# A change to a kernel

A Trainium2 kernel in Tile. Each change is traced through the code before it is run; then its result is given, and at the end why.

## The inputs

From the reference program:

~~~python
D_MODEL = 1024
BATCH = 1
SEQ = 512
DEPTH = 1
HEAD_DIM = 128
DN_HEADS = D_MODEL // 256
DN_WIDTH = DN_HEADS * HEAD_DIM
CONV_WIDTH = 4
CHUNK = 64
SWA_GROUPS = ((128, 1), (512, 4), (2048, 16))
N_GROUPS = 3
SWA_HEADS = D_MODEL // 256
SWA_WIDTH = SWA_HEADS * HEAD_DIM
ROPE_DIM = HEAD_DIM // 4
ROPE_THETA = 500000.0
N_BRANCHES = 2
EPS = 1e-6
NEG_INF = -1e30
IN_SIZES = (3 * DN_WIDTH, DN_WIDTH, DN_HEADS, DN_HEADS,
            N_GROUPS * SWA_WIDTH, N_GROUPS * SWA_WIDTH, N_GROUPS * SWA_WIDTH, SWA_WIDTH,
            N_BRANCHES * D_MODEL)
IN_COLS = sum(IN_SIZES)
DEPTH_2 = 2
N_MEM = 256
GRID_W = 64
Q_BLOCK = 128
NEG_INF_2 = -1e30
D_FF = 2816
MLA_HEADS = 8
MLA_Q_LORA = 256
MLA_KV_LORA = 128
MLA_NOPE = 64
MLA_ROPE = 32
MLA_QK = MLA_NOPE + MLA_ROPE
MLA_V = 64
ROPE_THETA_2 = 10000.0
SWA_HEADS_2 = 4
SWA_KV_HEADS = 2
SWA_GROUP = SWA_HEADS_2 // SWA_KV_HEADS
SWA_DH = 64
SWA_WINDOW = 128
NA_HEADS = 4
NA_DH = 64
NA_KR = 8
NA_KC = 16
MEM_HEADS = 4
def setup_inputs(seed=0):
    out = dict(first_inputs(seed))
    for name, value in second_inputs(seed + 1).items():
        if name != "x":
            out[name + "_2"] = value
    return out
def setup_inputs(seed=0):
    import zlib
    import numpy as np
    out = dict(_drawn_inputs(seed))
    spreads = {}
    factors = {'norm_w': 3.901,
     'dn_dt_bias': 8.0,
     'dn_norm_w': 5.719,
     'q_norm_w': 8.0,
     'k_norm_w': 8.0,
     'ffn1_norm_2': 4.515,
     'mla_q_norm_2': 6.844,
     'mla_kv_norm_2': 3.129,
     'mla_q_gain_2': 6.515,
     'mla_k_gain_2': 6.236,
     'swa_q_gain_2': 8.0,
     'swa_k_gain_2': 8.0,
     'swa_sink_2': 6.525,
     'na_q_gain_2': 8.0,
     'na_k_gain_2': 8.0,
     'mem_norm_x_2': 8.0,
     'mem_norm_m_2': 8.0,
     'mem_q_gain_2': 8.0,
     'mem_k_gain_2': 8.0,
     'ffn2_norm_2': 7.004}
    for name, (base, spread) in spreads.items():
        noise = np.random.default_rng([zlib.crc32(name.encode()), seed]).standard_normal(out[name].shape)
        drawn = base * np.exp(spread * noise) if base else spread * noise
        out[name] = __import__('jax').numpy.asarray(drawn.astype(out[name].dtype))
    for name, factor in factors.items():
        out[name] = (out[name] * factor).astype(out[name].dtype)
    return out
~~~

## The kernel

This version passes the check below. Parts that the changes do not touch are left out, as marked.

~~~python
from contextlib import ExitStack
import numpy as np
import concourse.bass as bass
import concourse.tile as tile
from concourse import mybir
F32 = mybir.dt.float32
F32R = mybir.dt.float32r
BF16 = mybir.dt.bfloat16
AF = mybir.ActivationFunctionType
OP = mybir.AluOpType
AX = mybir.AxisListType
T = 512
D = 1024
KD = D // 128
L2 = 2
FF = 2816
NFF = FF // 128
HFF = NFF // 2
EPS = 1e-6
NEG = -1e30
CH = 2176
def _cols(v, n):
    return np.ascontiguousarray(v.reshape(n, 128).T)
def _ktile(w):
    k, c = w.shape
    return np.ascontiguousarray(w.reshape(k // 128, 128, c).transpose(1, 0, 2)).reshape(128, -1)
def _chunks(w, width):
    return np.stack([_ktile(w[:, i:i + width]) for i in range(0, w.shape[1], width)])
class Packer:
    def __init__(self):
        self.parts, self.at, self.n = [], {}, 0
    def add(self, name, a):
        a = np.asarray(a, np.float32).reshape(128, -1)
        self.at[name] = (self.n, a.shape[1])
        self.parts.append(a)
        self.n += a.shape[1]
    def array(self):
        return np.ascontiguousarray(np.concatenate(self.parts, axis=1))
def _rows(v):
    v = np.asarray(v, np.float32).reshape(1, -1)
    return np.broadcast_to(v, (128, v.shape[1]))
def _rope_tables(theta):
    inv = np.float32(1) / (np.float32(theta) ** (np.arange(0, 32, 2, dtype=np.float32) / np.float32(32)))
    if theta == 500000.0:
        inv = np.float32(theta) ** (-np.arange(0, 32, 2, dtype=np.float32) / np.float32(32))
    ang = np.arange(T, dtype=np.float32)[:, None] * inv[None, :]
    return np.cos(ang).astype(np.float32), np.sin(ang).astype(np.float32)
def _masks_first():
    l = np.arange(128)[:, None]
# ... lines 50 to 52 left out
    for delta in (3, 2, 1, 0, -1, -2, -3):
# ... lines 54 to 57 left out
        else:
            ok = (df >= 1) & (df <= 32)
        parts.append(ok)
    parts.append(df >= 0)
    parts.append((df >= 0) & (df % 4 == 0))
    return np.where(np.stack(parts, 1), np.float32(0), np.float32(NEG)).reshape(128, -1)
def _masks_inverse():
    a = np.arange(128)
    same = (a[:, None] // 64) == (a[None, :] // 64)
    parts = [np.where(same & (a[:, None] <= a[None, :]), 0.0, NEG)]
    for b in (1, 2, 4, 8, 16, 32):
        m = ((a[:, None] // (2 * b)) == (a[None, :] // (2 * b))) & (a[:, None] // b > a[None, :] // b)
        parts.append(np.where(m, -1.0, 0.0))
        if b == 1:
            parts.append(np.where(m.T, -1.0, 0.0))
    return np.stack(parts, 1).reshape(128, 1024)
MASKS = {"maskT": 0, "M1": 1, "M1T": 2, "M2": 3, "M4": 4, "M8": 5, "M16": 6, "M32": 7}
def _bias_swa():
    q = np.arange(128)[:, None, None]
    h = np.arange(4)[None, :, None]
    k = np.arange(384)[None, None, :] - 128
    dist = np.abs(q - k)
    slope = (2.0 ** (-2.0 * (h + 1))).astype(np.float32)
    return np.where(dist <= 128, -slope * dist.astype(np.float32), np.float32(NEG)).astype(np.float32).reshape(128, -1)
# ... lines 82 to 95 left out
def prep(I):
    I = {k: np.asarray(v) for k, v in I.items()}
    A = {}
# ... lines 99 to 105 left out
    for l in range(L2):
# ... lines 107 to 110 left out
        for n, d in (("mla", 64), ("swa", 64), ("na", 64), ("mem", 64)):
            for s in "qk":
                g = I[f"{n}_{s}_gain_2"][l]
                if n == "mla":
# ... lines 115 to 126 left out
    p.add("alog", _rows(np.tile(I["dn_a_log"][0], 4)))
    p.add("dt", _rows(np.tile(I["dn_dt_bias"][0], 4)))
# ... lines 129 to 135 left out
    A["cb"] = _masks_inverse()
    p.add("mask", _masks_first())
    c, s = _rope_tables(500000.0)
    cc = np.concatenate([c, c], 1).reshape(128, 4, 32)
    ss = np.concatenate([-s, s], 1).reshape(128, 4, 32)
    p.add("cos", cc)
    p.add("sin", ss)
    A["c1"] = p.array()
    P1 = p
    p = Packer()
    p.add("swab", _bias_swa())
    c, s = _rope_tables(10000.0)
    p.add("cos", np.concatenate([c, c], 1).reshape(4, 128, 32).transpose(1, 0, 2))
    p.add("sin", np.concatenate([-s, s], 1).reshape(4, 128, 32).transpose(1, 0, 2))
    A["c2"] = p.array()
    P2 = p
    w = I["w_in"][0]
    ba = np.zeros((D, 128), np.float32)
    ba[:, :8] = w[:, 2048:2056]
    A["w_ba"] = _ktile(ba)
    A["w_qkv"] = _chunks(w[:, :1536], 256)
    A["w_dnz"] = _chunks(w[:, 1536:2048], 256)
    o = 2056
    sw = w[:, o:o + 4608].reshape(D, 3, 3, 4, 128).transpose(0, 3, 1, 2, 4).reshape(D, 4608)
    A["w_swa"] = _chunks(sw, 256)
    o += 4608
    A["w_swz"] = _chunks(w[:, o:o + 512], 256)
    o += 512
    A["w_gate"] = _chunks(w[:, o:o + 2048], 256)
    A["w_bdn"] = _chunks(I["w_branch_dn"][0], 512)
    A["w_bsw"] = _chunks(I["w_branch_swa"][0], 512)
    A["w_out"] = _chunks(I["w_out"][0], 256)
    for l in range(L2):
        for n in ("ffn1", "ffn2"):
            w = I[f"{n}_w_in_2"][l]
            w = np.concatenate([w[:, :FF].reshape(D, NFF, 128), w[:, FF:].reshape(D, NFF, 128)], axis=2).reshape(D, -1)
            A[f"{n}_a{l}"] = _chunks(w, 256)
            w = I[f"{n}_w_out_2"][l]
            A[f"{n}_b{l}"] = np.concatenate([_chunks(w[:FF // 2], 128), _chunks(w[FF // 2:], 128)])
        w = I["w_mix_in_2"][l]
        A[f"mixq{l}"] = _ktile(w[:, :256])
        A[f"mixkv{l}"] = _ktile(w[:, 256:384])
        sq = w[:, 416:672].reshape(D, 4, 64)[:, [0, 2, 1, 3]].reshape(D, 256)
        za = np.concatenate([w[:, 384:416], sq, w[:, 672:928]], axis=1)
        A[f"mixA{l}"] = _chunks(za, 272)
        A[f"mixN{l}"] = _chunks(w[:, 928:], 256)
        w = I["mla_w_uq_2"][l]
        A[f"uq{l}"] = np.stack([_ktile(w[:, :384]), _ktile(w[:, 384:])])
        A[f"ukv{l}"] = I["mla_w_ukv_2"][l].reshape(128, 2, 4, 2, 64).transpose(1, 0, 3, 2, 4).reshape(2, 128, 512)
        w = I["w_mix_out_2"][l]
        A[f"mixo_mla{l}"] = _chunks(w[:512], 256)
        A[f"mixo_swa{l}"] = _chunks(w[512:768], 512)
        A[f"mixo_na{l}"] = _chunks(w[768:], 512)
        A[f"memq{l}"] = _chunks(I["mem_w_q_2"][l], 256)
        A[f"memkv{l}"] = _chunks(I["mem_w_kv_2"][l], 256)
        A[f"memo{l}"] = _ktile(I["mem_w_o_2"][l])
        A[f"nab{l}"] = _bias_na(I["na_rel_bias_2"][l])
    A = {k: np.ascontiguousarray(v, np.float32) for k, v in A.items()}
    return A, (P0.at, P1.at, P2.at)
class Prog:
    def __init__(self, ctx, tc, A, at, O):
        self.tc, self.nc, self.A, self.at, self.O = tc, tc.nc, A, at, O
        P = lambda n, b, **k: ctx.enter_context(tc.tile_pool(name=n, bufs=b, **k))
# ... lines 199 to 207 left out
        PS = bass.MemoryType.PSUM
        self.q_acc = P("acc", 3, space=PS)
        self.q_s = P("ss", 2, space=PS)
        self.q_t = P("st", 3, space=PS)
        self.due, self.clock, self.bg = [], 0, []
        self.room(768, raw=3, k=1, p=3, pt=2)
    def room(self, width, **pools):
        if self.scope:
            self.scope.close()
        self.scope = self.ctx.enter_context(ExitStack())
        self.width = width
        for name, bufs in pools.items():
            setattr(self, f"p_{name}", self.scope.enter_context(self.tc.tile_pool(name=f"{name}{width}", bufs=bufs)))
    def start(self):
        self.cst = self.const("cst", self.at[0])
        self.ident = self.c("ident")
        self.ones = self.c("ones")
        self.half = self.p_c.tile([128, 1], F32, name="half")
        self.nc.vector.memset(self.half, -0.5)
    def later(self, n, fn, *a):
        self.due.append((self.clock + n, len(self.due), fn, a))
    def tick(self, steps=1):
        self.clock += 1
        while True:
            run = [d for d in self.due if d[0] <= self.clock]
            if not run:
                break
            d = min(run, key=lambda d: d[0])
            self.due.remove(d)
            d[2](*d[3])
        for _ in range(steps):
            self.step()
    def step(self):
        while self.bg:
            try:
                next(self.bg[0])
                return True
            except StopIteration:
                self.bg.pop(0)
        return False
    def flush(self):
        while self.due:
            self.tick(0)
        while self.step():
            pass
    def const(self, name, at, pool=None):
        n = self.A[name].shape[1]
        t = (pool or self.p_c).tile([128, n], F32, name=name, tag=name)
        self.nc.sync.dma_start(t, self.A[name])
        return t, at
    def c(self, name, src=None):
        t, at = src or self.cst
        o, n = at[name]
        return t[:, o:o + n]
    def b(self, dt=F32):
        return self.p_b.tile([128, 512], dt, name="b", tag="b")
    def p(self):
        return self.p_p.tile([128, self.width], F32, name="p", tag="p")
    def pt(self, dt=F32):
        return self.p_pt.tile([128, self.width], dt, name="pt", tag="pt")
    def x4(self, dt=F32R):
        return self.p_x.tile([128, 4, 512], dt, name="x", tag="x")
    def h(self, dt=F32):
        return self.p_h.tile([128, 4, 512], dt, name="h", tag="h")
    def acc(self):
        return self.q_acc.tile([128, 512], F32, name="acc", tag="acc")
    def ss(self):
        return self.q_s.tile([128, 512], F32, name="ss", tag="ss")
    def st(self):
        return self.q_t.tile([128, 512], F32, name="st", tag="st")
    def small(self, n=32):
        assert n <= 32
        return self.p_s.tile([128, 32], F32, name="s", tag="s", bufs=17)[:, :n]
    def chunk3(self, ap, k, parts=1, low=None):
        nc = self.nc
        low = low or nc.vector
        c = ap.shape[1] // k
        per = k if k * c <= CH // 2 else -(-k // 2)
        hi, lo = [], []
        for k0 in range(0, k, per):
            m = min(per, k - k0) * c
            h = self.p_w.tile([128, CH // 2], F32R, name="wh", tag="wh")
            l = self.p_w.tile([128, CH // 2], F32R, name="wl", tag="wl")
            r = self.p_raw.tile([128, CH // 2], F32, name="raw", tag="raw")
            nc.sync.dma_start(r[:, :m], ap[:, k0 * c:k0 * c + m])
            for i in range(parts):
                s = slice(i * m // parts, (i + 1) * m // parts)
                nc.scalar.activation(h[:, s], r[:, s], AF.Copy)
                low.tensor_tensor(l[:, s], r[:, s], h[:, s].bitcast(F32), op=OP.subtract)
            hi += [h[:, o:o + c] for o in range(0, m, c)]
            lo += [l[:, o:o + c] for o in range(0, m, c)]
        return hi, lo
    def split(self, src, hi, lo, scale=None):
        nc = self.nc
        if scale is None:
            nc.scalar.activation(hi, src, AF.Copy)
            nc.vector.tensor_tensor(lo, src, hi.bitcast(F32), op=OP.subtract)
        else:
            nc.scalar.activation(hi, src, AF.Copy, scale=scale)
            nc.vector.scalar_tensor_tensor(lo, src, scale, hi.bitcast(F32), op0=OP.mult, op1=OP.subtract)
    def gemm_f(self, ps, wh, wl, c0, c1, x, first=True, last=True):
        mm = self.nc.tensor.matmul
        n = len(x)
        for k, (xh, xl) in enumerate(x):
            a, b = wh[k][:, c0:c1], wl[k][:, c0:c1]
            mm(ps, a, xh, start=first and k == 0, stop=False)
            mm(ps, a, xl, start=False, stop=False)
            mm(ps, b, xh, start=False, stop=last and k == n - 1)
    def gemm_f2(self, pa, pb, wh, wl, c0, x, late=1):
        mm = self.nc.tensor.matmul
        n = len(x)
        for ks in (range(n - late), range(n - late, n)):
            for ps, c in ((pa, c0), (pb, c0 + 128)):
                for k in ks:
                    a, b = wh[k][:, c:c + 128], wl[k][:, c:c + 128]
                    mm(ps, a, x[k][0], start=k == 0, stop=False, skip_group_check=True)
                    mm(ps, a, x[k][1], start=False, stop=False, skip_group_check=True)
                    mm(ps, b, x[k][0], start=False, stop=k == n - 1, skip_group_check=True)
    def gemm_t(self, ps, x, sel, wh, wl, c0, c1, ks=None):
        mm = self.nc.tensor.matmul
        n = len(x)
        part = dict(skip_group_check=True) if ks else {}
        for k in ks or range(n):
            a, b = sel(x[k][0]), sel(x[k][1])
            mm(ps, a, wh[k][:, c0:c1], start=k == 0, stop=False, **part)
            mm(ps, a, wl[k][:, c0:c1], start=False, stop=False, **part)
            mm(ps, b, wh[k][:, c0:c1], start=False, stop=k == n - 1, **part)
    def turn(self, ps, src, n=4):
        for i in range(n):
            self.nc.tensor.transpose(ps[:, i * 128:(i + 1) * 128], src(i), self.ident)
    def rsqrt(self, out, ms, scale, eps=EPS):
        n = ms.shape[1]
        self.nc.vector.tensor_scalar(out, ms, scale, eps, op0=OP.mult, op1=OP.add)
        self.nc.gpsimd.tensor_tensor(out, out, self.half.to_broadcast([128, n]), op=OP.pow)
    def norm_split(self, xt, gain, out=None, n=T, parts_first=False):
        return Norm(self, xt, gain, out, n, parts_first)
    def col_sums(self, acc, sels):
        ps = self.st()
        for i, s in enumerate(sels):
            self.nc.tensor.matmul(ps[:, i:i + 1], s(acc), self.ones[:, 0:1], start=True, stop=True)
        return ps[:, :len(sels)]
    def row_ps(self, cols):
        ps = self.ss()
        for i in range(4):
            self.nc.tensor.matmul(ps[:, i * 128:(i + 1) * 128], cols[:, i:i + 1].to_broadcast([128, 128]),
                                  self.ident, start=True, stop=True)
        return ps
    def row(self, cols, R=None):
        ps = self.row_ps(cols)
        if R is None:
            R = self.p_r.tile([128, 512], F32, name="R", tag="R")
        self.nc.scalar.activation(R, ps, AF.Copy)
        return R
    def piped(self, items, lag=2):
        n = len(items)
        for i in range(n + lag + 1):
            for stage, j in ((1, i - lag), (0, i), (2, i - lag - 1)):
                if 0 <= j < n:
                    items[j][stage]()
            yield
    def pipe(self, items, lag=2, steps=1):
        for _ in self.piped(items, lag):
            self.tick(steps)
class Norm:
    def __init__(self, g, xt, gain, out=None, n=T, parts_first=False):
        self.g, self.acc, self.parts, self.n = g, None, [], n
        for k in range(KD):
# ... lines 375 to 377 left out
            g.split(xt(k), xh, xl, gain[:, k:k + 1])
            self.parts.append((xh, xl))
            if not parts_first:
                self.acc = self.add(self.acc, xt(k), None)
# ... lines 382 to 384 left out
        self._rc = self._R = None
    def add(self, acc, x, scale, engine=None):
        g, nc = self.g, self.g.nc
        sq = g.b()[:, :self.n]
        if scale is None:
            nc.scalar.activation(sq, x, AF.Square)
        else:
            nc.scalar.activation(sq, x, AF.Square, scale=scale)
        if acc is None:
            return sq
        (engine or nc.gpsimd).tensor_tensor(acc, acc, sq, op=OP.add)
        return acc
    def cols(self, extra=()):
        if self._rc is None:
            g = self.g
            sels = [nat(i) for i in range(self.n // 128)] + list(extra)
            self._rc = g.p_s.tile([128, 8], F32, name="rc", tag="rc", bufs=3)[:, :len(sels)]
            g.rsqrt(self._rc, g.col_sums(self.acc, sels), 1.0 / D)
        return self._rc
    def row(self):
        if self._R is None:
            self._R = self.g.row(self.cols())
        return self._R
def nat(i):
    return lambda t: t[:, i * 128:(i + 1) * 128]
def mod4(r):
    return lambda t: t[:, r:T:4]
def by_col(t):
    return t.rearrange("p (r c) -> p c r", r=8)
def bc(col, n):
    return col[:, :, None].to_broadcast([128, col.shape[1], n])
def tview(xt):
    return lambda k: xt[k // 4][:, k % 4]
def hs(h):
    return slice(h * 128, (h + 1) * 128)
def v3(t):
    return t.rearrange("p (h i) -> p h i", h=4)
def first_block(g):
    nc, A = g.nc, g.A
    xt = [g.h(), g.h()]
    X = tview(xt)
# ... lines 426 to 434 left out
    C = lambda n: g.c(n, c1)
    cb = g.p_k.tile([128, 8, 128], BF16, name="cb", tag="cb")
# ... lines 437 to 440 left out
    CB = lambda n: cb[:, MASKS[n]][:, None].to_broadcast([128, 4, 128])
    identb = g.p_k.tile([128, 128], BF16, name="identb", tag="identb")
# ... lines 443 to 445 left out
    col = g.p_s.tile([128, 12, 16], F32, name="col", bufs=1)
# ... lines 447 to 450 left out
    def rates():
        rc = norm.cols([mod4(i) for i in range(4)])
        R = norm.row()
        ba = g.b()
        nc.vector.tensor_tensor(ba[:8], psba[:8], R[:8], op=OP.mult)
        g.later(1, rates2, ba)
    def rates2(ba):
        ps = g.st()
# ... lines 459 to 472 left out
    def decays():
        ps = g.st()
        nc.tensor.matmul(ps[:, 0:16], C("tri"), cv(GG), start=True, stop=True)
        nc.tensor.matmul(ps[:, 16:32], C("suf"), cv(GG), start=True, stop=True)
        nc.scalar.activation(col[:, EGC:EGC + 2].rearrange("p a b -> p (a b)"), ps[:, :32], AF.Exp)
        nc.vector.tensor_tensor(cv(FK), cv(EGC), cv(BETA), op=OP.mult)
# ... lines 479 to 508 left out
    S = {}
    egl = g.p_s.tile([128, 4, 2, 4], F32, name="egl", bufs=1)
# ... lines 511 to 530 left out
    def values():
        S["vb"] = g.h()
        for p in range(4):
            ps = g.st()
            g.turn(ps, lambda h: qkv[2][:, h, hs(p)])
            nc.vector.tensor_tensor(v3(S["vb"][:, p]), v3(ps), bc(cp(BETA, p), 128), op=OP.mult)
            yield
    def decay(p):
        G = g.b()
        nc.gpsimd.tensor_tensor(v3(G), C("tri")[:, None].to_broadcast([128, 4, 128]), bc(cp(GG, p), 128), op=OP.mult)
        return G
    def between(p):
        G = decay(p)
        yield
        ps = g.ss()
        nc.tensor.matmul(ps, C("suf"), G, start=True, stop=False)
        nc.tensor.matmul(v3(ps), identb, CB("maskT"), start=False, stop=True)
        dts[p] = g.b()
        nc.scalar.activation(dts[p], ps, AF.Exp)
    def gram(name, p, rhs):
        if name not in S:
            S[name] = g.h()
        ps = g.ss()
        for h in range(4):
            nc.tensor.matmul(ps[:, hs(h)], qkv[1][:, h, hs(p)], rhs[:, h, hs(p)], start=True, stop=True)
        nc.vector.tensor_tensor(S[name][:, p], ps, dts[p], op=OP.mult)
    def key_grams():
        for p in range(4):
            yield from between(p)
            yield
            gram("N", p, S["kb"])
        S.pop("kb")
    def query_grams():
        S["qe"] = g.h()
        G = decay(0)
        for p in range(4):
# ... lines 567 to 572 left out
            if p < 3:
                G = decay(p + 1)
# ... lines 575 to 591 left out
    rc, R = norm.cols(), norm.row()
# ... lines 593 to 597 left out
    for p in range(4):
        N = N4[:, p]
        Ts[p], Us[p] = T4[:, p], g.b()
        ps = g.st()
# ... lines 602 to 607 left out
    def part(t, b, i):
        return t.rearrange("p (h n two b) -> p h n two b", h=4, two=2, b=b)[:, :, :, i]
    def packed(ps, b):
        return ps[:, :256].rearrange("p (h n b) -> p h n b", h=4, b=b)
    def inv_mm(ps, lhsT, rhs):
        for h in range(4):
            nc.tensor.matmul(ps[:, h], lhsT[:, hs(h)], rhs[:, h], start=True, stop=True)
    def inv_x(p, b):
        ps = packed(g.ss(), b)
        inv_mm(ps, N4[:, p], part(Ts[p], b, 0))
        m = cb[:, MASKS[f"M{b}"]].rearrange("p (n two b) -> p n two b", two=2, b=b)[:, :, 0]
        nc.vector.tensor_tensor(part(Xs[p], b, 0), ps, m[:, None].to_broadcast([128, 4, 64 // b, b]), op=OP.mult)
    def inv_tu(p, b):
        X = Xs.pop(p)
# ... lines 622 to 648 left out
    for _ in inverse():
        g.tick()
    g.flush()
    qkv.clear()
    nw4 = g.h()
    for p in range(4):
        ps = g.ss()
        for h in range(4):
            nc.tensor.matmul(ps[:, hs(h)], S["kbg"][:, p, hs(h)], Us[p][:, hs(h)], start=True, stop=True)
        nc.scalar.activation(nw4[:, p], ps, AF.Copy, scale=-1.0)
    S.pop("kbg")
    z4, dnT = g.h(), g.h()
    dng = C("dng")
    def scan():
        St = None
        for p in range(4):
            U = Us.pop(p)
# ... lines 666 to 670 left out
            for c in range(2):
# ... lines 672 to 675 left out
                if not first:
                    for h in range(4):
                        nc.tensor.matmul(psv[r, hs(h)], nw4[:, p, hc(h)], St[:, hs(h)], start=False, stop=True, skip_group_check=True)
                nc.scalar.activation(vn[r], psv[r], AF.Copy)
                if not last:
                    Sn = g.p()[:, :512]
# ... lines 682 to 699 left out
            sq = g.b()
            nc.scalar.activation(sq, pso, AF.Square)
            ms, f = g.small(8), g.small(4)
            rq = cp(RQ, p)
            nc.vector.reduce_sum(ms[:, 0:4], v3(sq), axis=AX.X)
            nc.vector.tensor_tensor(ms[:, 4:8], rq, rq, op=OP.mult)
            nc.vector.tensor_tensor(ms[:, 0:4], ms[:, 0:4], ms[:, 4:8], op=OP.mult)
            g.rsqrt(f, ms[:, 0:4], 1.0 / 128)
            nc.vector.tensor_tensor(f, f, rq, op=OP.mult)
            o = g.b()
            nc.vector.tensor_tensor(v3(o), v3(pso), bc(f, 128), op=OP.mult)
            nc.gpsimd.tensor_tensor(o, o, z4[:, p], op=OP.mult)
            g.later(4, finish, p, o)
    def finish(p, o):
        ps = g.st()
        g.turn(ps, lambda h: o[:, hs(h)])
        dst = dnT.rearrange("p h (r l) -> p h r l", r=4)[:, :, :, p * 32:p * 32 + 32]
        nc.scalar.activation(dst, ps.rearrange("p (h l r) -> p h r l", h=4, r=4), AF.Copy)
    for half in range(2):
        wh, wl = g.chunk3(A["w_dnz"][half], 8)
        for p in range(4):
            ps = g.acc()
            g.gemm_t(ps[:, :256], x, nat(p), wh, wl, 0, 256)
            z = z4[:, p, half * 256:half * 256 + 256]
            nc.scalar.activation(z, ps[:, :256], AF.Silu, scale=rc[:, p:p + 1])
            zv = z.rearrange("p (h d) -> p h d", h=2)
            nc.gpsimd.tensor_tensor(zv, zv, dng[:, None].to_broadcast([128, 2, 128]), op=OP.mult)
            if half == 0 and p == 0:
                g.bg.append(scan())
            g.tick()
    zs4 = g.h()
    xm, xm4 = [g.b() for k in range(4)], None
    for half in range(2):
        wh, wl = g.chunk3(A["w_swz"][half], 8)
        if half == 0:
            xm4 = g.h()
            for k in range(KD):
                xm.append(xm4[:, k - 4]) if k >= 4 else None
                nc.sync.dma_start(xm[k], A["xm"][k])
        for j in range(2):
# ... lines 740 to 743 left out
            nc.scalar.activation(z, z, AF.Silu)
            g.tick(2)
    gn = g.c("norm_w")
    for k in range(KD):
        g.split(xm[k], *x[k], gn[:, k:k + 1])
    R = g.row(rc[:, 4:8])
    swT = g.h()
    def attn_first(hd, q4, k4, v4):
        sc = 128 ** -0.5
        mask = C("mask")
        pso = g.ss()
        for r in range(4):
            s0, s1 = g.ss(), g.ss()
            nc.tensor.matmul(s0, q4[:, 0, hs(r)], k4[:, 0], start=True, stop=True)
            for i in (1, 2):
                nc.tensor.matmul(s1[:, hs(i - 1)], q4[:, i, hs(r)], k4[:, i, hs(r)], start=True, stop=True)
            P = g.p()
            m = g.small(6)
            nc.vector.tensor_tensor_reduce(P[:, :512], s0, mask[:, (3 - r) * 128:(7 - r) * 128], -sc, 3e38, OP.add, OP.min, m[:, 0:1])
            nc.vector.tensor_tensor_reduce(P[:, 512:], s1[:, :256], mask[:, 896:1152], -sc, m[:, 0:1], OP.add, OP.min, m[:, 1:2])
            nc.scalar.activation(P, P, AF.Exp, scale=-1.0, bias=m[:, 1:2], accum_out=m[:, 2:3])
            nc.vector.reciprocal(m[:, 3:4], m[:, 2:3])
            nc.vector.tensor_scalar(P, P, m[:, 3:4], None, op0=OP.mult)
            yield
            t0, t1 = g.st(), g.st()
            PT = g.pt()
            g.turn(t0, lambda i: P[:, hs(i)])
            g.turn(t1, lambda i: P[:, hs(4 + i)], 2)
            nc.scalar.activation(PT[:, :512], t0, AF.Copy)
            nc.vector.tensor_copy(PT[:, 512:], t1[:, :256])
            yield
            for i in range(6):
                v = v4[:, i, 0:128] if i < 4 else v4[:, r, hs(i - 3)]
                nc.tensor.matmul(pso[:, hs(r)], v, PT[:, hs(i)], start=i == 0, stop=i == 5)
        by_r = lambda t: t.rearrange("p (r l) -> p r l", r=4)
        nc.vector.tensor_tensor(by_r(swT[:, hd]), by_r(pso), zs4[:, hd].rearrange("p (l r) -> p r l", r=4), op=OP.mult)
        yield
    gain = {0: C("qg").rearrange("p (g d) -> p g d", g=3), 1: C("kg").rearrange("p (g d) -> p g d", g=3)}
    cos, sin = C("cos").rearrange("p (r d) -> p r d", r=4), C("sin").rearrange("p (r d) -> p r d", r=4)
    heads = {}
    def prepare(ys, blocks, qk):
        n = len(qk)
        ms, f = g.small(4 * n), g.small(4 * n)
        y4 = lambda t: t.rearrange("p (r b d) -> p r b d", r=2, b=2)
        for i in range(2):
            y = y4(ys[i])[:, :, qk[0]:qk[-1] + 1]
            sv = y4(g.b())[:, :, :n]
            nc.scalar.activation(sv, y, AF.Square)
            nc.vector.reduce_sum(ms[:, i * 2 * n:(i + 1) * 2 * n].rearrange("p (r b) -> p r b", r=2), sv, axis=AX.X)
        g.rsqrt(f, ms, 1.0 / 128)
        for r in range(4):
            for jj, j in enumerate(qk):
                i = blocks[j][1]
                y = y4(ys[r // 2])[:, r % 2, j]
                nc.vector.scalar_tensor_tensor(y, y, f[:, r * n + jj:r * n + jj + 1], gain[i // 3][:, i % 3], op0=OP.mult, op1=OP.mult)
        for i in range(2):
            y = y4(ys[i])[:, :, qk[0]:qk[-1] + 1]
            co = cos[:, 2 * i:2 * i + 2, None].to_broadcast([128, 2, n, 32])
            si = sin[:, 2 * i:2 * i + 2, None].to_broadcast([128, 2, n, 32])
            tv = g.b()[:, :64 * n].rearrange("p (r b d) -> p r b d", r=2, b=n)
            nc.gpsimd.tensor_tensor(tv[..., 0:16], y[..., 16:32], si[..., 0:16], op=OP.mult)
            nc.gpsimd.tensor_tensor(tv[..., 16:32], y[..., 0:16], si[..., 16:32], op=OP.mult)
            nc.gpsimd.tensor_tensor(y[..., 0:32], y[..., 0:32], co, op=OP.mult)
            nc.gpsimd.tensor_tensor(y[..., 0:32], y[..., 0:32], tv, op=OP.add)
    def place(ys, blocks, qk):
        for j in qk:
            hd, i = blocks[j]
            ps = g.st()
            g.turn(ps, lambda r: ys[r // 2].rearrange("p (r b d) -> p r b d", r=2, b=2)[:, r % 2, j])
            nc.scalar.activation(heads[hd][i // 3][:, i % 3], ps, AF.Copy)
    for ci in range(18):
        wh, wl = g.chunk3(A["w_swa"][ci], 8)
        blocks = [divmod(2 * ci + j, 9) for j in range(2)]
        for hd, i in blocks:
            if i == 0:
                heads[hd] = (g.h(), g.h(), g.h())
        qk = [j for j in range(2) if blocks[j][1] < 6]
        ys = [g.b(), g.b()] if qk else []
        for r in range(4):
            ps = g.acc()
            g.gemm_t(ps[:, :256], x, nat(r), wh, wl, 0, 256)
            if qk:
                c = slice(qk[0] * 128, qk[-1] * 128 + 128)
                y = ys[r // 2].rearrange("p (r n) -> p r n", r=2)[:, r % 2]
                nc.scalar.activation(y[:, c], ps[:, c], AF.Copy, scale=rc[:, 4 + r:5 + r])
            for j, (hd, i) in enumerate(blocks):
                if i >= 6:
                    nc.scalar.activation(heads[hd][2][:, r, hs(i - 6)], ps[:, hs(j)], AF.Copy, scale=rc[:, 4 + r:5 + r])
            g.tick()
        if qk:
            prepare(ys, blocks, qk)
            g.later(4, place, ys, blocks, qk)
        for hd, i in blocks:
            if i == 8:
                g.bg.append(attn_first(hd, *heads[hd]))
    parts = {}
    def branch(i, src):
        hi, lo = g.h(F32R), g.h(F32R)
        for k in range(4):
            g.split(src[:, k], hi[:, k], lo[:, k])
        parts[i] = [(hi[:, k], lo[:, k]) for k in range(4)]
    sig = []
    for m in range(8):
        wh, wl = g.chunk3(A["w_gate"][m], 8)
        for j in range(2):
            ps = g.acc()
            g.gemm_f(ps, wh, wl, j * 128, j * 128 + 128, x)
            k = 2 * m + j
            if k % 4 == 0:
                sig.append(g.h())
            s = sig[k // 4][:, k % 4]
            nc.vector.tensor_tensor(s, ps, R, op=OP.mult)
            nc.scalar.activation(s, s, AF.Sigmoid)
            if k == 9:
                branch(0, dnT)
            if k == 13:
                branch(1, swT)
            g.tick(2)
    g.flush()
    merged = []
    for half in range(2):
        wd = g.chunk3(A["w_bdn"][half], 4)
        ws = g.chunk3(A["w_bsw"][half], 4)
        for j in range(4):
# ... lines 868 to 878 left out
            g.split(a, mh, ml)
            merged.append((mh, ml))
    xt = [g.h(), g.h()]
    X = tview(xt)
# ... lines 883 to 885 left out
        wh, wl = g.chunk3(A["w_out"][m], 8)
        pa, pb = g.acc(), g.acc()
        g.gemm_f2(pa, pb, wh, wl, 0, merged, 2 if m == 0 else 1)
        for j, ps in enumerate((pa, pb)):
# ... lines 890 to 892 left out
def ffn(g, name, l, xt, x, row, done=None):
    nc, A = g.nc, g.A
    X = tview(xt)
    wa, wb = A[f"{name}_a{l}"], A[f"{name}_b{l}"]
    for half in range(2):
        hh, hl = [g.h(F32R) for _ in range(3)], [g.h(F32R) for _ in range(3)]
        hv = [(hh[f // 4][:, f % 4], hl[f // 4][:, f % 4]) for f in range(HFF)]
        for f in range(HFF):
# ... lines 901 to 904 left out
            R = row()
# ... lines 906 to 910 left out
            g.split(t, *hv[f])
            g.tick()
        for d in range(KD):
            wh, wl = g.chunk3(wb[half * KD + d], HFF)
            cuts = (0, 256, T) if done and half and d == KD - 1 else (0, T)
            for c in map(slice, cuts, cuts[1:]):
# ... lines 917 to 919 left out
                if done and half:
                    done(d, c)
            g.tick()
class Attn:
    def __init__(self, g, nh, d, qT, kT, v, o, window=None, bias=None, sink=None, done=None, by_head=False, per=1):
        self.g, self.nh, self.d, self.qT, self.kT, self.v, self.o = g, nh, d, qT, kT, v, o
        self.window, self.bias, self.sink, self.done, self.by_head = window, bias, sink, done, by_head
        self.st, self.per, self.step = {}, per, nh // per
    def items(self):
        order = [(h, i) for h in range(self.nh) for i in range(4)] if self.by_head else [(i, h) for i in range(4) for h in range(self.nh // self.per)]
        return [tuple((lambda f, a=a, b=b: (lambda: f(a, b)))(f) for f in (self.scores, self.turn, self.values)) for a, b in order]
    def tile_head(self, a, b):
        return (b, a) if self.by_head else (a, b)
    def scores(self, a, b):
# ... lines 934 to 938 left out
        if b == 0:
            self.st[a] = g.small(32)
            self.bt = self.bias(i) if self.bias else None
        m, w, per = self.st[a], n * 128, self.per
        s = g.ss()[:, :per * w]
        for j in range(per):
            sj = s[:, j * w:(j + 1) * w]
            q, k = self.qT(h + j * self.step, i), self.kT(h + j * self.step)
# ... lines 947 to 953 left out
        P = g.p()
        mx, l = (m[:, o + b:o + b + (per - 1) * self.step + 1:self.step] for o in (0, n_in))
        if self.bt:
            nc.vector.tensor_tensor_reduce(P[:, :w], s, self.bt(h, lo, hi), -1.0,
                                           self.sink[:, h:h + 1] if self.sink is not None else 3e38, OP.add, OP.min, mx)
            nc.scalar.activation(P[:, :w], P[:, :w], AF.Exp, scale=-1.0, bias=mx, accum_out=l)
        else:
            nc.vector.tensor_reduce(mx, s.rearrange("p (j k) -> p j k", j=per) if per > 1 else s, axis=AX.X, op=OP.max, negate=True)
            for j in range(per):
                c = slice(j * w, (j + 1) * w)
                nc.scalar.activation(P[:, c], s[:, c], AF.Exp, bias=mx[:, j:j + 1], accum_out=l[:, j:j + 1])
        self.st[a, b] = P
    def turn(self, a, b):
        g, nc = self.g, self.g.nc
        i, h = self.tile_head(a, b)
        lo, hi = self.window(i)
        n = (hi - lo) * self.per
        P = self.st.pop((a, b))
        t = g.st()
        g.turn(t, lambda k: P[:, hs(k)], n)
        PT = g.pt()
        if self.per > 1:
            nc.vector.tensor_copy(PT[:, :n * 128], t[:, :n * 128])
        else:
            nc.scalar.activation(PT[:, :n * 128], t[:, :n * 128], AF.Copy)
        self.st[a, b] = PT
    def values(self, a, b):
# ... lines 981 to 984 left out
        PT = self.st.pop((a, b))
# ... lines 986 to 1007 left out
class Latent:
    def __init__(self, g, q, k, v):
        self.g, self.q, self.k, self.v, self.st = g, q, k, v, {}
        self.acc, self.o = None, None
    def items(self):
        return [tuple((lambda f=f, h=h, n=n: f(h, n)) for f in (self.scores, self.turn, self.values)) for h in range(8) for n in range(4)]
    def scores(self, h, i):
        g, nc = self.g, self.g.nc
        if (h % 2, i) == (0, 0):
            self.st["m", h // 2] = g.small(16)
        m, n = self.st["m", h // 2], 2 * i + h % 2
        mx, l = m[:, n:n + 1], m[:, 8 + n:9 + n]
        s = g.ss()
        nc.tensor.matmul(v3(s), self.q[h // 4][:96, i, hs(h % 4)], self.k[h // 4][:96, :, hs(h % 4)], start=True, stop=True)
        P = g.p()
        nc.vector.tensor_reduce(mx, s, axis=AX.X, op=OP.max, negate=True)
        self.last = nc.scalar.activation(P, s, AF.Exp, bias=mx, accum_out=l)
        self.st[h, i] = P
    def turn(self, h, n):
        g, nc = self.g, self.g.nc
        i, b = n - n % 2, n % 2
        t = g.st()
        for k in range(2):
            for j in range(2):
                nc.tensor.transpose(t[:, hs(2 * k + j)], self.st[h, i + j][:, hs(2 * b + k)], g.ident)
        hi, lo = g.pt(F32R), g.pt(F32R)
        g.split(t, hi, lo)
        self.st["t", h, n] = hi, lo
    def values(self, h, n):
# ... lines 1037 to 1040 left out
        ps = self.ps[:, i * 256:i * 256 + 256]
        P = self.st.pop(("t", h, n))
# ... lines 1043 to 1068 left out
    def out(self, gain):
        g, nc = self.g, self.g.nc
        rc = g.small(4)
        g.rsqrt(rc, g.col_sums(self.acc, [nat(i) for i in range(4)]), 1.0 / 512)
        ps = g.row_ps(rc)
        hi, lo, parts = g.h(F32R), g.h(F32R), []
        for k in range(4):
            o = self.o[:, k]
            nc.vector.tensor_tensor(o, o, ps, op=OP.mult)
            parts.append((hi[:, k], lo[:, k]))
            g.split(o, *parts[-1], gain[:, k:k + 1])
        return parts
def near(i):
    return max(i - 1, 0), min(i + 2, 4)
def head_norm(g, z, nh, d):
    nc = g.nc
    sq = g.b()[:, :nh * d]
    zv, sv = z.rearrange("p (h d) -> p h d", h=nh), sq.rearrange("p (h d) -> p h d", h=nh)
    m = g.small(2 * nh)
    nc.scalar.activation(sq, z, AF.Square)
    nc.vector.reduce_sum(m[:, :nh], sv, axis=AX.X)
    g.rsqrt(m[:, nh:2 * nh], m[:, :nh], 1.0 / d)
    nc.vector.tensor_tensor(zv, zv, bc(m[:, nh:2 * nh], d), op=OP.mult)
def gain_col(g, name, l, scale):
    t = g.small(1)
    g.nc.vector.scalar_tensor_tensor(t, g.c(f"{name}qg{l}"), scale, g.c(f"{name}kg{l}"), op0=OP.mult, op1=OP.mult)
    return t
def rope_tables(g, c2, l, s, tab):
    gain = g.c(f"mla{s}r{l}")
    nc = g.nc
    cos = g.c("cos", c2).rearrange("p (i d) -> p i d", i=4)
    sin = g.c("sin", c2).rearrange("p (i d) -> p i d", i=4)
    nc.gpsimd.tensor_tensor(tab[:, 0], cos, gain[:, None].to_broadcast([128, 4, 32]), op=OP.mult)
    nc.gpsimd.tensor_tensor(tab[:, 1, :, 0:16], sin[:, :, 0:16], gain[:, None, 16:32].to_broadcast([128, 4, 16]), op=OP.mult)
    nc.gpsimd.tensor_tensor(tab[:, 1, :, 16:32], sin[:, :, 16:32], gain[:, None, 0:16].to_broadcast([128, 4, 16]), op=OP.mult)
    return tab
def rope(g, y, tab, i, nh):
    nc = g.nc
    tv = g.b()[:, :nh * 32].rearrange("p (h d) -> p h d", h=nh)
    co = tab[:, 0, i:i + 1].to_broadcast([128, nh, 32])
    nc.gpsimd.tensor_tensor(tv[..., 0:16], y[..., 16:32], tab[:, 1, i:i + 1, 0:16].to_broadcast([128, nh, 16]), op=OP.mult)
    nc.gpsimd.tensor_tensor(tv[..., 16:32], y[..., 0:16], tab[:, 1, i:i + 1, 16:32].to_broadcast([128, nh, 16]), op=OP.mult)
    nc.gpsimd.tensor_tensor(y, y, co, op=OP.mult)
    nc.gpsimd.tensor_tensor(y, y, tv, op=OP.add)
class MemKV:
    def __init__(self, g, l):
        nc, A = g.nc, g.A
# ... lines 1116 to 1118 left out
        def X(k):
            if k % 2 == 0:
                self.raw = g.b()
                nc.sync.dma_start(self.raw, A["mem"][:, k * 256:(k + 2) * 256])
            return self.raw[:, (k % 2) * 256:(k % 2) * 256 + 256]
# ... lines 1124 to 1127 left out
    def project(self, kv):
        g, nc, z = self.g, self.g.nc, self.v if kv else self.k
        wh, wl = g.chunk3(g.A[f"memkv{self.l}"][kv], 8)
        for i in range(2):
            ps = g.acc()
            g.gemm_t(ps[:, :256], self.norm.parts, nat(i), wh, wl, 0, 256)
            nc.scalar.activation(z[:, i * 256:(i + 1) * 256], ps[:, :256], AF.Copy, scale=self.norm.cols()[:, i:i + 1])
            g.tick()
        if kv == 0:
            head_norm(g, z, 8, 64)
            g.later(4, self.turn)
    def turn(self):
        g = self.g
        ps = g.st()
        g.turn(ps, lambda n: self.k[:, (n % 2) * 256 + (n // 2) * 128:(n % 2) * 256 + (n // 2) * 128 + 128])
        self.kT = g.b(F32R), g.b(F32R)
        g.split(ps, *self.kT)
def mixer(g, l, xt, c2):
    nc, A = g.nc, g.A
    X = tview(xt)
# ... lines 1148 to 1153 left out
    def latent(k, ps, gain):
        sq = g.b()
        nc.scalar.activation(sq, ps, AF.Square)
        g.split(ps, chi[:, k], clo[:, k], gain)
        sqs.append(sq)
    wh, wl = g.chunk3(A[f"mixq{l}"], 8)
# ... lines 1160 to 1165 left out
    wh, wl = g.chunk3(A[f"mixkv{l}"], 8)
    ps = g.acc()
    g.gemm_f(ps, wh, wl, 0, 128, x)
    latent(2, ps, g.c(f"mlakv{l}"))
    rc = g.p_s.tile([128, 8], F32, name="rc", tag="rc", bufs=3)
    ps = g.st()
# ... lines 1172 to 1174 left out
    fc = g.p_s.tile([128, 8], F32, name="fc", tag="fc", bufs=1)
    def latent_norms():
        ps = g.st()
# ... lines 1178 to 1189 left out
    kr = g.p_s.tile([128, 4, 32], F32, name="kr", tag="kr", bufs=1)
# ... lines 1191 to 1193 left out
        wh, wl = nw
# ... lines 1195 to 1208 left out
    def turned(z, c, hi, lo, gain=None):
        ps = g.st()
        g.turn(ps, lambda i: z[:, i, hs(c)])
        g.split(ps, hi, lo, gain)
# ... lines 1213 to 1219 left out
    def group(name, o, i, k0):
        m, sq = g.small(2), g.b()
        nc.scalar.activation(sq[:, :256], o[:, i, :256], AF.Square, accum_out=m[:, 0:1])
        g.rsqrt(m[:, 1:2], m[:, 0:1], 1.0 / 256)
        nc.vector.tensor_scalar(o[:, i, :256], o[:, i, :256], m[:, 1:2], None, op0=OP.mult)
        if name == "na":
            turns.append((name, o, i, k0))
        else:
            g.later(3, group_turn, name, o, i, k0)
    def group_turn(name, o, i, k0):
        if name not in parts:
            t = g.h(F32R) if name == "na" else g.p_k.tile([128, 4, 512], F32R, name="og", tag="og")
            parts[name] = [(t[:, k], t[:, 2 + k]) for k in range(2)]
        ps = g.st()
# ... lines 1234 to 1246 left out
    def swa_bias(j):
        return lambda h, lo, hi: swab[:, h, (lo - j + 1) * 128:(hi - j + 1) * 128]
# ... lines 1249 to 1252 left out
    tabs = g.p_k.tile([128, 2, 2, 4, 32], F32, name="tabs", tag="tabs")
# ... lines 1254 to 1257 left out
    def na_tile(c, j, y):
        ps = g.st()
        g.turn(ps, lambda i: y[:, hs(i)])
        k = 2 * c + j
        dst = zn[:, :, hs(k)] if c < 2 else znv[:, :, hs(j)]
        nc.vector.tensor_tensor(dst, v3(ps), bc(rc[:, 4:8], 128), op=OP.mult)
        if k == 3:
            for i in range(4):
                head_norm(g, zn[:, i], 8, 64)
# ... lines 1267 to 1269 left out
    def vpart(i, hh):
        return zs[:, i, 256:] if hh else znv[:, i, 256:]
    def split_values(hh):
        mv[hh] = g.h(F32R)
        for i in range(4):
            z = mv[hh][:, i].rearrange("p (a b d) -> p a b d", a=2, b=4)
            v = vpart(i, hh).rearrange("p (a b d) -> p a b d", a=2, b=2)
            nc.scalar.activation(z[:, :, 0::3], v, AF.Copy)
            nc.gpsimd.tensor_tensor(z[:, :, 1:3], v, z[:, :, 0::3].bitcast(F32), op=OP.subtract)
    def heads_out(y, dst, i, q):
        ps = g.st()
        for h in range(4):
            nc.tensor.transpose(ps[:96, hs(h)], y[:, h * 96:(h + 1) * 96], g.ident)
        if q:
            nc.scalar.activation(dst[:96, i], ps[:96], AF.Copy, scale=qcol[:96])
        else:
            nc.vector.tensor_copy(dst[:96, i], ps[:96])
    h4 = lambda t: t.rearrange("p (h d) -> p h d", h=4)
    kk = g.p_s.tile([128, 4, 32], F32, name="kk", tag="kk", bufs=1)
    ks = g.small(4)
    uw = {}
    def queries(hh, i):
        if i == 0:
            mq[hh] = g.x4(F32) if hh else g.h()
            uw["q"] = g.chunk3(A[f"uq{l}"][hh], 2)
        wq, q = uw["q"], mq[hh]
        y = g.b()[:, :384]
        ps = g.acc()
        g.gemm_t(ps[:, :384], cq, nat(i), *wq, 0, 384)
        nc.scalar.activation(y, ps[:, :384], AF.Copy, scale=fc[:, i:i + 1])
        head_norm(g, y, 4, 96)
        rope(g, h4(y)[:, :, 64:], tq, i, 4)
        g.later(3, heads_out, y, q, i, True)
# ... lines 1303 to 1312 left out
        ps = g.acc()
# ... lines 1314 to 1317 left out
        ps = g.acc()
# ... lines 1319 to 1328 left out
    def mla_prep(items):
        for f, hh, i in items:
            f(hh, i)
            yield
    g.bg.append(mla_prep([(queries, 0, i) for i in range(4)]))
    for c in range(3):
        wh, wl = nw
# ... lines 1336 to 1346 left out
    def out_proj(name):
        w, x = A[f"mixo_{name}{l}"], parts[name]
        n = 8 // len(x)
        for m in range(KD // n):
            wh, wl = g.chunk3(w[m], len(x))
            for j in range(n):
                ps, d = g.ss(), n * m + j
                g.gemm_f(ps, wh, wl, j * 128, j * 128 + 128, x)
                nc.vector.tensor_tensor(X(d), X(d), ps, op=OP.add)
                yield
    def na_bias(j):
        lo, hi = near(j)
        t = [g.b()[:, :384] for h in range(4)]
        for h in range(4):
            nc.sync.dma_start(t[h][:, :(hi - lo) * 128], A[f"nab{l}"][j][:, h, (lo - j + 1) * 128:(hi - j + 1) * 128])
        return lambda h, lo, hi: t[h][:, :(hi - lo) * 128]
    g.bg.append(mla_prep([(f, hh, i) for f, hh in ((keys, 0), (queries, 1), (keys, 1)) for i in range(4)]))
# ... lines 1364 to 1378 left out
    def rest():
        yield
        split_values(1)
        for n, t in enumerate(turns):
            g.later(1 + n, group_turn, *t)
        for _ in range(20):
            yield
        yield from out_proj("na")
# ... lines 1387 to 1401 left out
def memory(g, l, xt, mem):
    nc, A = g.nc, g.A
    X = tview(xt)
    norm = g.norm_split(X, g.c(f"mem_norm_x{l}"))
    wh, wl = g.chunk3(A[f"memq{l}"][0], 8)
    qT = g.h(F32R)
    gq = gain_col(g, "mem", l, 0.125)
    def place(i, z):
        ps = g.st()
        g.turn(ps, lambda hp: z[:, hs(hp)], 2)
        g.split(ps[:, :256].rearrange("p (k t) -> p k t", k=2), qT[:, :2, hs(i)], qT[:, 2:, hs(i)], gq)
    def query(i, ps):
        z = g.b()[:, :256]
        nc.scalar.activation(z, ps[:, :256], AF.Copy, scale=norm.cols()[:, i:i + 1])
        head_norm(g, z, 4, 64)
        g.later(2, place, i, z)
# ... lines 1418 to 1428 left out
    def turned(i):
        ps = g.st()
        g.turn(ps, lambda c: o[:, i, hs(c)], 2)
        kv = ps[:, :256].rearrange("p (k t) -> p k t", k=2)
        g.split(kv, hi[:, 0:2, hs(i)], lo[:, 0:2, hs(i)])
        if i == 1:
            g.bg.append(out(0))
    def out(hf):
        if not w:
            w["o"] = g.chunk3(A[f"memo{l}"], 2)
        c = slice(hf * 256, hf * 256 + 256)
        parts = [(hi[:, k, c], lo[:, k, c]) for k in range(2)]
        for k in range(KD):
            ps = g.acc()[:, :256]
            g.gemm_f(ps, *w["o"], k * 128, k * 128 + 128, parts)
            nc.vector.tensor_tensor(X(k)[:, c], X(k)[:, c], ps, op=OP.add)
            yield
# ... lines 1446 to 1449 left out
    ps = g.ss()
# ... lines 1451 to 1457 left out
def last_norm(g, xt, gain):
    nc = g.nc
    X = tview(xt)
# ... lines 1461 to 1473 left out
        ps, rc = g.st(), g.small(2)
# ... lines 1475 to 1478 left out
        ps, R = g.ss()[:, c], g.b()[:, c]
# ... lines 1480 to 1488 left out
def second_block(g, xt):
    nc = g.nc
    X = tview(xt)
# ... lines 1492 to 1495 left out
    for l in range(L2):
# ... lines 1497 to 1502 left out
        if l + 1 < L2:
            gg = g.p_s.tile([128, 8], F32, name="gg", tag="gg", bufs=1)
# ... lines 1505 to 1523 left out
def body(tc, A, at, O):
    with ExitStack() as ctx:
        g = Prog(ctx, tc, A, at, O)
        second_block(g, first_block(g))
def kernel(**inputs):
# ... lines 1529 to 1533 left out
    A = {k[3:]: nc.dram_tensor(k, v.shape, mybir.dt.from_np(v.dtype), kind="ExternalInput").ap() for k, v in arrays.items()}
    O = {"out": nc.dram_tensor("out_0", (KD, 128, T), F32, kind="ExternalOutput").ap()}
# ... lines 1536 to 1541 left out
~~~

## The check

Each version is built for the chip and then run in the instruction-level simulator with its race detector on. The run must end, and the outputs must be finite and agree with the reference within bounds. A version can fail by a data race, a semaphore race, a deadlock, NaN or inf, wrong values, a read of memory that it has not written, or a refusal by the build. The simulator fills memory that was never written with NaN and refuses most reads of bytes that still belong to an earlier tile. Tile gives a tile its slot at its first write; tiles of one tag take their slots in the order in which the code first writes them, while other ready work may be reordered; a deadlock over slots is found when the kernel is built.

## Change 1, to the kernel above

~~~diff
--- before.py
+++ after.py
@@ -157,7 +157,7 @@
     A["w_dnz"] = _chunks(w[:, 1536:2048], 256)
     o = 2056
     sw = w[:, o:o + 4608].reshape(D, 3, 3, 4, 128).transpose(0, 3, 1, 2, 4).reshape(D, 4608)
-    A["w_swa"] = _chunks(sw, 256)
+    A["w_swa"] = _chunks(sw, 512)
     o += 4608
     A["w_swz"] = _chunks(w[:, o:o + 512], 256)
     o += 512
@@ -282,7 +282,7 @@
         nc = self.nc
         low = low or nc.vector
         c = ap.shape[1] // k
-        per = k if k * c <= CH // 2 else -(-k // 2)
+        per = -(-k // -(-2 * k * c // CH))
         hi, lo = [], []
         for k0 in range(0, k, per):
             m = min(per, k - k0) * c
@@ -781,26 +781,25 @@
     gain = {0: C("qg").rearrange("p (g d) -> p g d", g=3), 1: C("kg").rearrange("p (g d) -> p g d", g=3)}
     cos, sin = C("cos").rearrange("p (r d) -> p r d", r=4), C("sin").rearrange("p (r d) -> p r d", r=4)
     heads = {}
+    y4 = lambda t: t.rearrange("p (b d) -> p b d", b=4)
     def prepare(ys, blocks, qk):
         n = len(qk)
         ms, f = g.small(4 * n), g.small(4 * n)
-        y4 = lambda t: t.rearrange("p (r b d) -> p r b d", r=2, b=2)
-        for i in range(2):
-            y = y4(ys[i])[:, :, qk[0]:qk[-1] + 1]
-            sv = y4(g.b())[:, :, :n]
-            nc.scalar.activation(sv, y, AF.Square)
-            nc.vector.reduce_sum(ms[:, i * 2 * n:(i + 1) * 2 * n].rearrange("p (r b) -> p r b", r=2), sv, axis=AX.X)
+        for r in range(4):
+            sv = y4(g.b())[:, :n]
+            nc.scalar.activation(sv, y4(ys[r])[:, qk[0]:qk[-1] + 1], AF.Square)
+            nc.vector.reduce_sum(ms[:, r * n:(r + 1) * n], sv, axis=AX.X)
         g.rsqrt(f, ms, 1.0 / 128)
         for r in range(4):
             for jj, j in enumerate(qk):
                 i = blocks[j][1]
-                y = y4(ys[r // 2])[:, r % 2, j]
+                y = y4(ys[r])[:, j]
                 nc.vector.scalar_tensor_tensor(y, y, f[:, r * n + jj:r * n + jj + 1], gain[i // 3][:, i % 3], op0=OP.mult, op1=OP.mult)
-        for i in range(2):
-            y = y4(ys[i])[:, :, qk[0]:qk[-1] + 1]
-            co = cos[:, 2 * i:2 * i + 2, None].to_broadcast([128, 2, n, 32])
-            si = sin[:, 2 * i:2 * i + 2, None].to_broadcast([128, 2, n, 32])
-            tv = g.b()[:, :64 * n].rearrange("p (r b d) -> p r b d", r=2, b=n)
+        for r in range(4):
+            y = y4(ys[r])[:, qk[0]:qk[-1] + 1]
+            co = cos[:, r:r + 1].to_broadcast([128, n, 32])
+            si = sin[:, r:r + 1].to_broadcast([128, n, 32])
+            tv = g.b()[:, :32 * n].rearrange("p (b d) -> p b d", b=n)
             nc.gpsimd.tensor_tensor(tv[..., 0:16], y[..., 16:32], si[..., 0:16], op=OP.mult)
             nc.gpsimd.tensor_tensor(tv[..., 16:32], y[..., 0:16], si[..., 16:32], op=OP.mult)
             nc.gpsimd.tensor_tensor(y[..., 0:32], y[..., 0:32], co, op=OP.mult)
@@ -809,30 +808,29 @@
         for j in qk:
             hd, i = blocks[j]
             ps = g.st()
-            g.turn(ps, lambda r: ys[r // 2].rearrange("p (r b d) -> p r b d", r=2, b=2)[:, r % 2, j])
+            g.turn(ps, lambda r: y4(ys[r])[:, j])
             nc.scalar.activation(heads[hd][i // 3][:, i % 3], ps, AF.Copy)
-    for ci in range(18):
+    for ci in range(9):
         wh, wl = g.chunk3(A["w_swa"][ci], 8)
-        blocks = [divmod(2 * ci + j, 9) for j in range(2)]
+        blocks = [divmod(4 * ci + j, 9) for j in range(4)]
         for hd, i in blocks:
             if i == 0:
                 heads[hd] = (g.h(), g.h(), g.h())
-        qk = [j for j in range(2) if blocks[j][1] < 6]
-        ys = [g.b(), g.b()] if qk else []
+        qk = [j for j in range(4) if blocks[j][1] < 6]
+        ys = [g.b() for r in range(4)] if qk else []
         for r in range(4):
             ps = g.acc()
-            g.gemm_t(ps[:, :256], x, nat(r), wh, wl, 0, 256)
+            g.gemm_t(ps, x, nat(r), wh, wl, 0, 512)
             if qk:
                 c = slice(qk[0] * 128, qk[-1] * 128 + 128)
-                y = ys[r // 2].rearrange("p (r n) -> p r n", r=2)[:, r % 2]
-                nc.scalar.activation(y[:, c], ps[:, c], AF.Copy, scale=rc[:, 4 + r:5 + r])
+                nc.scalar.activation(ys[r][:, c], ps[:, c], AF.Copy, scale=rc[:, 4 + r:5 + r])
             for j, (hd, i) in enumerate(blocks):
                 if i >= 6:
                     nc.scalar.activation(heads[hd][2][:, r, hs(i - 6)], ps[:, hs(j)], AF.Copy, scale=rc[:, 4 + r:5 + r])
-            g.tick()
+            g.tick(2)
         if qk:
             prepare(ys, blocks, qk)
-            g.later(4, place, ys, blocks, qk)
+            g.later(2, place, ys, blocks, qk)
         for hd, i in blocks:
             if i == 8:
                 g.bg.append(attn_first(hd, *heads[hd]))
~~~

### Trace

1. The diff, hunk by hunk.
   - `prep`: `w_swa` is cut into 9 chunks of 512 columns instead of 18 of 256.
   - `chunk3`: `per` has a new formula. It touches tags `wh`, `wl`, `raw` (1088 columns each).
   - `prepare`: `y4` moves out and becomes a 4-block view of one `b` tile per r. `ms`, `f`, `sv`, `tv`, `cos`, `sin` are indexed per r.
   - `place`: it reads `y4(ys[r])[:, j]`.
   - `ci` loop: 9 trips, 4 blocks each, four `ys` tiles, a full 512-column `acc` bank, `g.tick(2)`, and `g.later(2, place, ...)` instead of 4.

2. Does `sw` still line up with `blocks`? Columns run head, then q/k/v, then group, then 128. Block number 4·ci+j gives `divmod(..., 9)` = (head, i), with 36 blocks in 9·4. Column j·128 of chunk ci is that block, so the layout agrees.

3. Does `per` keep each piece within 1088 columns?
   - k=8, c=512: -8192//2176 = -4, so 4 pieces and per = 2; m = 1024.
   - k=8, c=256: -4096//2176 = -2, per = 4, as before.
   - k=8, c=272: exactly -2, per = 4, m = 1088.
   - k=11, c=128: -2816//2176 = -2, per = 6, m = 768 then 640.
   - k=2, c=1024: per = 1. k=2, c=384: per = 2. k=4, c=256: -2048//2176 = -1, per = 4.

   Every listed size fits, and the order of `hi` and `lo` over k is kept.

4. Can four `wh` and four `wl` pieces be live together? The bufs of `p_w` are in left-out lines. `wd = g.chunk3(A["w_bdn"][half], 4)` and `ws` are 2048 columns each, so two pieces each, and both are taken before the j loop. That shows four in use at once if both feed that loop, whose body is partly left out. The next chunk's pieces wait only on the earlier chunk's matmuls, which need no later weight slot; no cycle appears in the printed lines.

5. Matmul shape: `g.gemm_t(ps, x, nat(r), wh, wl, 0, 512)` writes 512 fp32, which is 2 KiB, one bank. The Trainium skill's PSUM page allows up to 512 output columns per matmul in one bank. The operand kinds are unchanged, so the instruction is legal.

6. Are the q/k columns contiguous, as `qk[0]..qk[-1]` assumes? The i values per trip are: ci=0: 0,1,2,3; ci=1: 4,5,6,7; ci=2: 8,0,1,2; ci=3: 3,4,5,6; ci=4: 7,8,0,1; ci=5: 2,3,4,5; ci=6: 6,7,8,0; ci=7: 1,2,3,4; ci=8: 5,6,7,8. The q/k sets are [0..3], [0,1], [1..3], [0..2], [2,3], [0..3], [3], [0..3], [0]. All are contiguous.

7. `prepare` indices: n is at most 4, so `g.small(4 * n)` asks for at most 16 of 32. `ms[:, r * n:(r + 1) * n]` receives the sums of [128, n, 128], and `f[:, r * n + jj]` reads the same place. `cos[:, r:r + 1]` is [128, 1, 32], broadcast to [128, n, 32]; `tv` is [128, n, 32]. Shapes match, and `y` is written by the scalar copies of the same columns `c` before it is read.

8. `b` slots: `place` of trip ci runs at the second tick of trip ci+1, when two new `ys` have been written, so six are live in program order; then four plus `sv` or `tv`. The bufs of `p_b` are left out. A delayed `ys` write can wait on `place`, which takes no `b` tile, so a wait there can be met. `xm` shows four `b` tiles held while `scan`, if it is still running, takes `sq` and `o`.

9. `h` slots: `attn_first(0)` is appended after ci=2 and needs nine steps; ci=3 gives eight, and the ninth, which writes `swT`, comes at ci=4, r=0. Before that, `heads[1][2]` is first written at ci=3 r=0 and `heads[1][0]` by `place` at ci=3 r=1. In the old loop `swT` is first written at old ci=7 r=0, after `heads[1][0]` and `heads[1][2]`, and before `heads[1][1]`. The set live together is the same.

10. Does `place` of every q/k block run before `attn_first` of that head reads it?
    - Head 0: blocks 4, 5 come in ci=1 and are placed at ci=2's second tick; the append follows ci=2. In time.
    - Head 1: blocks 12 to 14 (ci=3) are placed in ci=4; the append is after ci=4. In time.
    - Head 2: blocks 20 to 23 (ci=5) are placed in ci=6; the append is after ci=6. In time.
    - Head 3: blocks 30, 31 (ci=7) are placed in ci=8. Block 32 is `divmod(32, 9)` = (3, 5), in ci=8 itself, together with 33 to 35. The append on i == 8 is also at the end of ci=8. This case needs following.

11. Clock after ci=8: call it C. `g.later(2, place, ys, blocks, qk)` is due at C+2, with qk = [0]. Then `g.bg.append(attn_first(3, ...))`. The next tick is in the gate loop, m=0, j=0: `g.tick(2)`. Nothing printed between them ticks (`chunk3`, `gemm_f` and the activations do not).
    - That tick sets the clock to C+1. The due test `d[0] <= self.clock` is C+2 <= C+1, false, so `place` does not run.
    - Is an older generator ahead in `bg`? `attn_first(2)` was appended after ci=6; ci=7 gives eight steps, ci=8's first step is the ninth, and the following call exhausts it. So `bg` holds only head 3, and two steps run at once.

12. The first step runs r=0 up to the first yield: for `i in (1, 2)` it issues `nc.tensor.matmul(s1[:, hs(i - 1)], q4[:, i, hs(r)], k4[:, i, hs(r)], ...)`. With i=2 it reads `k4[:, 2, 0:128]`, which is `heads[3][1][:, 2]`. Its only writer is `nc.scalar.activation(heads[hd][i // 3][:, i % 3], ps, AF.Copy)` for i=5, issued at the next tick. Slices 0 and 1 of the tile are already written, so the tile has its slot, but slice 2 has no write from this tile.

13. Could dependency tracking rescue it? The read is traced before the write, so the edge makes the write wait for the read. The read takes either the leftover of an earlier `h` tile or bytes never filled. In the old loop block 32 was in ci=16 and was placed at the fourth tick of ci=17, before the append after ci=17.

14. Ranking: the fault in steps 11 to 13 follows from the Python issue order, so it holds on every schedule. Slot depths in steps 4 and 8 are only unseen, with no cycle shown. The forecast is a failure at the matmul of head 3, r=0, i=2, by reading key slice 2 before its tile wrote it.

Verdict before the run: it reads memory that it has not written, or goes out of bounds (chance of passing: 4 in 100).

### Result

The version read memory that it had not written, or went out of bounds.

~~~text
RuntimeError: Attempt to read data for sbuf tensor h_3553 (id: 418) accessed memory that's potentially conflicting with
  - h_2523 (line 271, 
~~~

## Trying a fix

Steps 11 and 12 found this: sbuf tensor h_3553 (id: 418) is likely `heads[3][1]`, and h_2523, a tile from line 271, where the message is cut, an earlier `h` tile. A repair must run `place` before the first step; delay 1 does, because `tick` serves `due` before `step`.

~~~diff
--- before.py
+++ after.py
@@ -831,5 +831,5 @@
         if qk:
             prepare(ys, blocks, qk)
-            g.later(2, place, ys, blocks, qk)
+            g.later(1, place, ys, blocks, qk)
         for hd, i in blocks:
             if i == 8:
~~~

At clock C+1 `place` writes key slice 2 of head 3, then the two steps read it. Every other block is placed one tick earlier, so fewer `ys` tiles stay live. The risk is slot order: `heads[1][1]` is now first written before `swT`, but query and key tiles of head 0 had their last reads at step seven, so room should exist. The unseen depths of `p_b` and `p_w` remain a smaller risk. Chance of passing: 85 in 100.

The patched version passed the check.

The run confirms that delay 1 cures the fault and leaves enough slots; the patched version was not run on a chip. It gives up one tick between `prepare` and `place` on every trip, though only head 3 needed that. Appending head 3's generator after its `place` would also mend it. The forecast's "the two steps read it" is wrong: the first step reads key slice 2, and the second only transposes `P`.

## Why change 1 failed

The deciding rule is that Tile takes dependencies in the order in which the code issues the accesses, so the later copy cannot feed this read.

The kernel before the change placed block 32 at the fourth tick of `ci`=17, before the append, so every key slice had its write first.

A chip would be harmed: the matmul would take another tile's data as keys.

The trace in hindsight. The forecast was right, and steps 11 and 12 decided it. Recounted, the q/k sets of step 6, the piece sizes of step 3 and the nine steps per head all hold.

Step 11's "`bg` holds only head 3" and step 9's count rest on `scan` being finished, which is partly left out; the results agree. Step 13 left open a leftover tile or unfilled bytes, and the message settles the leftover. The slot doubt of step 4 closes with the pass of the patched version. For step 8 that pass covers the `b` tiles only with `place` one tick earlier; for the longer hold there is the failing version, which was built and ran as far as this read.

To carry over. When a change puts more blocks in one loop trip, recheck, for the last trip above all, that each deferred write comes due before the first read of it in any background generator; earlier steps that do not read it may run before.
